# A change to a kernel

A Trainium2 kernel in Tile. Each change is traced through the code before it is run; then its result is given, and at the end why.

## The inputs

From the reference program:

~~~python
D_MODEL = 1024
BATCH = 1
SEQ = 2048
DEPTH = 1
CTX_LEN = 256
GRID_W = 64
D_FOURIER = 512
N_FOURIER_GROUPS = 4
FOURIER_GROUP = D_FOURIER // N_FOURIER_GROUPS
D_RET = 512
N_RET_HEADS = 4
RET_HEAD_DIM = D_RET // N_RET_HEADS
D_MIX = D_FOURIER + D_RET
IN_SPLITS = (D_FOURIER, 2 * D_FOURIER, 2 * D_FOURIER + D_RET,
             2 * D_FOURIER + 2 * D_RET, 2 * D_FOURIER + 3 * D_RET)
D_IN = 2 * D_FOURIER + 4 * D_RET
RET_CHUNK = 128
ROPE_BASE = 10000.0
QK_SCALE = RET_HEAD_DIM ** -0.5
EPS = 1e-6
kernel_name = "hymba_fnet_retnet_prefix_dit_block"
_drawn_inputs = setup_inputs
def setup_inputs(seed: int = 0) -> dict:
    key = jax.random.key(seed)
    ks = jax.random.split(key, 16)
    n = jax.random.normal
    base_gamma = 1.0 - 2.0 ** (-5.0 - np.arange(N_RET_HEADS, dtype=np.float32))
    base_logit = jnp.asarray(np.log(base_gamma / (1.0 - base_gamma)), jnp.float32)
    return {
        "x": n(ks[0], (BATCH, SEQ, D_MODEL), jnp.float32),
        "c": n(ks[1], (BATCH, D_MODEL), jnp.float32),
        "ctx": n(ks[2], (BATCH, CTX_LEN, D_MODEL), jnp.float32),
        "c_ctx": n(ks[3], (D_MODEL,), jnp.float32),
        "w_ada": n(ks[4], (DEPTH, D_MODEL, 3 * D_MODEL), jnp.float32) * (0.5 * D_MODEL ** -0.5),
        "b_ada": n(ks[5], (DEPTH, 3 * D_MODEL), jnp.float32) * 0.01,
        "g_pre": 1.0 + 0.02 * n(ks[6], (DEPTH, D_MODEL), jnp.float32),
        "g_post": 1.0 + 0.02 * n(ks[7], (DEPTH, D_MODEL), jnp.float32),
        "w_in": n(ks[8], (DEPTH, D_MODEL, D_IN), jnp.float32) * D_MODEL ** -0.5,
        "w_fourier": n(ks[9], (DEPTH, N_FOURIER_GROUPS, FOURIER_GROUP, FOURIER_GROUP), jnp.float32) * FOURIER_GROUP ** -0.5,
        "decay_logit": base_logit[None, None, :] + 0.05 * n(ks[10], (DEPTH, 2, N_RET_HEADS), jnp.float32),
        "ret_gn_gain": 1.0 + 0.02 * n(ks[11], (DEPTH, D_RET), jnp.float32),
        "w_out": n(ks[12], (DEPTH, D_MIX, D_MODEL), jnp.float32) * D_MIX ** -0.5,
    }
def setup_inputs(seed=0):
    import zlib
    import numpy as np
    out = dict(_drawn_inputs(seed))
    spreads = {}
    factors = {'b_ada': 4.183, 'g_pre': 5.489, 'g_post': 8.0, 'ret_gn_gain': 8.0}
    for name, (base, spread) in spreads.items():
        noise = np.random.default_rng([zlib.crc32(name.encode()), seed]).standard_normal(out[name].shape)
        drawn = base * np.exp(spread * noise) if base else spread * noise
        out[name] = __import__('jax').numpy.asarray(drawn.astype(out[name].dtype))
    for name, factor in factors.items():
        out[name] = (out[name] * factor).astype(out[name].dtype)
    return out
~~~

## The kernel

This version passes the check below. Parts that the changes do not touch are left out, as marked.

~~~python
import math
from contextlib import ExitStack
import numpy as np
import concourse.bass as bass
import concourse.tile as tile
from concourse import mybir
from concourse._compat import with_exitstack
F32 = mybir.dt.float32
F32R = mybir.dt.float32r
AF = mybir.ActivationFunctionType
ALU = mybir.AluOpType
P = 128
# ... lines 13 to 16 left out
NH = 4
NCH = SEQ // P
NT = SEQ // 256
# ... lines 20 to 23 left out
def hymba_kernel(ctx: ExitStack, tc: tile.TileContext, a: dict, out: bass.AP):
    nc = tc.nc
    cst = ctx.enter_context(tc.tile_pool(name="cst", bufs=1))
    units = ctx.enter_context(tc.tile_pool(name="units", bufs=20))
    w4 = ctx.enter_context(tc.tile_pool(name="w4", bufs=4))
    w2 = ctx.enter_context(tc.tile_pool(name="w2", bufs=16))
    w1 = ctx.enter_context(tc.tile_pool(name="w1", bufs=2))
# ... lines 31 to 35 left out
        return units.tile(shape, dt, tag="unit", name=name)
    def wk(shape, name, dt=F32):
        return w2.tile(shape, dt, tag="w2", name=name)
    def ps(name, shape=(P, 512)):
        return psp.tile(list(shape), F32, tag="ps", name=name)
    def lo_of(dst, src, hi):
        nc.vector.tensor_tensor(out=dst, in0=src, in1=hi.bitcast(F32), op=ALU.subtract)
    def tt(dst, x, y, op):
        nc.vector.tensor_tensor(out=dst, in0=x, in1=y, op=op)
# ... lines 45 to 67 left out
    def x_load_k(t):
        xks = []
        for b in range(2):
            xks.append(w4.tile([P, DM], F32, tag="w4", name="xk"))
# ... lines 72 to 87 left out
    def x_norm_mul(xt, rstd):
        pr = prs.pop(0)
# ... lines 90 to 98 left out
    def h_split(xt, nm, part=None, hl=None):
# ... lines 100 to 102 left out
        nc.scalar.copy(hl[0][:, ks, :], xt[:, ks, :])
# ... lines 104 to 107 left out
    def w_split(wu, kt, raw, gain=None, eng=nc.vector, part=(0, 1)):
        hi, lo = wu[kt // 2][:, 0, kt % 2, :], wu[kt // 2][:, 1, kt % 2, :]
        if 0 in part:
            if gain is None:
                nc.scalar.copy(hi, raw)
# ... lines 113 to 116 left out
        if gain is None:
            eng.tensor_tensor(out=lo, in0=raw, in1=hi.bitcast(F32), op=ALU.subtract)
        else:
            nc.vector.scalar_tensor_tensor(out=lo, in0=raw, scalar=gain, in1=hi.bitcast(F32),
                                           op0=ALU.mult, op1=ALU.subtract)
# ... lines 122 to 132 left out
        cs = w1.tile([P, 3, 64], F32, tag="cs", name="cs")
        nc.sync.dma_start(out=cs, in_=a["rot"][c])
        return cs
    def rotary(src, cs, eng=nc.gpsimd):
        ra = wk([P, NH, P], "ka")
        rb = wk([P, NH, 2, 64], "kb")
        s4 = src.rearrange("p (h a f) -> p h a f", h=NH, a=2)
        tt(ra.rearrange("p h (a f) -> p (h a) f", a=2), src.rearrange("p (h f) -> p h f", f=64),
           cs[:, 0, :].unsqueeze(1).to_broadcast([P, 2 * NH, 64]), ALU.mult)
        tt(rb, s4[:, :, ::-1, :], cs[:, 1:3, :].unsqueeze(1).to_broadcast([P, NH, 2, 64]),
           ALU.mult)
        eng.tensor_tensor(out=ra, in0=ra, in1=rb.rearrange("p h a f -> p h (a f)"), op=ALU.add)
        return ra
# ... lines 146 to 163 left out
    def kv_operands(kr, v):
        ks = [wk([P, NH, P], n, F32R) for n in ("khi", "klo")]
        nc.scalar.copy(ks[0], kr)
        lo_of(ks[1], kr, ks[0])
        vs = []
        for j in range(2):
# ... lines 170 to 176 left out
            nc.scalar.copy(hi, t)
# ... lines 178 to 205 left out
    def x0_sq(i, q, on_dve=False):
# ... lines 207 to 209 left out
        if on_dve:
            tt(o, x, x, ALU.mult)
        else:
            nc.scalar.activation(o, x, AF.Square)
    def x0_add(i, x, y, n=2):
        s_ = sq0[i]
        tt(s_[:, x:x + n], s_[:, x:x + n], s_[:, y:y + n], ALU.add)
# ... lines 217 to 227 left out
    def x0_rows(rstd):
# ... lines 229 to 232 left out
        rb.append(pr)
    def x0_copy(i):
        r = wk([P, 256], "prs")
        nc.scalar.copy(r, rb[i])
        rb[i] = r
# ... lines 238 to 242 left out
    def load_raw(kt, behind=None):
        raws[kt] = w4.tile([P, 2, 512], F32, tag="w4", name="wraw")
# ... lines 245 to 253 left out
    def ada_rows(kt):
# ... lines 255 to 261 left out
        nc.scalar.copy(arows[kt], pg)
    def ada_cols(kt):
        pm = ps("pm", (P, 2, 2))
        rows, m = arows.pop(kt), m_all[kt]
# ... lines 266 to 271 left out
    def w_hi(kt, js=(0, 1)):
        for j in js:
            wu = (wk_u, wv_u)[j]
            nc.scalar.copy(wu[kt // 2][:, 0, kt % 2, :], raws[kt][:, j, :])
    def w_lo(kt, eng, js=(0, 1)):
        raw = raws[kt]
        for j in js:
            wu = (wk_u, wv_u)[j]
            hi, lo = wu[kt // 2][:, 0, kt % 2, :], wu[kt // 2][:, 1, kt % 2, :]
            eng.tensor_tensor(out=lo, in0=raw[:, j, :], in1=hi.bitcast(F32), op=ALU.subtract)
    def mod_z(i, kt):
        z = xt0[i][:, kt, :]
        nc.vector.scalar_tensor_tensor(out=z, in0=z, scalar=m_all[kt][:, 1 - i, 1:2], in1=rb[i],
# ... lines 285 to 291 left out
    def mod_lo(i, kt):
        z, sh = xt0[i][:, kt, :], m_all[kt][:, 1 - i, 0:1]
        hi, lo = hl0[i][0][:, kt, :].bitcast(F32), hl0[i][1][:, kt, :]
        nc.vector.scalar_tensor_tensor(out=lo, in0=z, scalar=sh, in1=hi, op0=ALU.add,
                                       op1=ALU.subtract)
# ... lines 297 to 334 left out
    def silu_c():
# ... lines 336 to 339 left out
        tt(csil, csil, c_col.rearrange("p (v k) -> p v k", v=2), ALU.mult)
# ... lines 341 to 363 left out
    def x_prep(t):
        xt, rstd = x_tiles.pop(t)
# ... lines 366 to 376 left out
    def ctx_states():
        Sb = st2.tile([P, NH, P], F32, tag="S", name="Sb")
        kb0 = None
        for b in range(2):
            pf, pb = kv_products(*ckv[b])
            Sn = st2.tile([P, NH, P], F32, tag="S", name="Sf")
            if b == 0:
                nc.scalar.copy(flat(Sn), pf)
                kb0 = wk([P, 512], "kb0")
                nc.scalar.copy(kb0, pb)
            else:
                scan(Sn, state["Sf"], pf, 0)
                kb1 = wk([P, NH, P], "kb1")
                nc.scalar.copy(flat(kb1), pb)
# ... lines 391 to 393 left out
    def kv_tail1(c, kr, v, kf, kb):
# ... lines 395 to 398 left out
        nc.scalar.copy(kT, pt)
        nc.sync.dma_start(out=d_st[c][:, 0, :], in_=kT)
    def kv_tail2(c, kr, v, kf, kb):
# ... lines 402 to 408 left out
        for j in range(2):
            nc.scalar.copy(kbs[:, 2 * j:2 * j + 2, :], pkv[j][:, :, 1, :])
# ... lines 411 to 422 left out
    def hl_split(dst, x):
        nc.scalar.copy(dst[:, 0], x)
        lo_of(dst[:, 1], x, dst[:, 0])
    def h_comb(t):
        a11, a12, a21, a22 = hraw.pop(t)
        A = hcs[t] = {}
        s1, s2 = wk([P, 4, P], "hs1"), wk([P, 4, P], "hs2")
        for n in ("A11", "A12", "S2"):
            A[n] = w4.tile([P, 2, 4, P], F32R, tag="w4", name=n)
# ... lines 432 to 434 left out
        hl_split(A["A11"], a11)
        hl_split(A["A12"], a12)
        tt(s1, a21, a22, ALU.add)
        tt(s2, s1, a11, ALU.subtract)
        hl_split(A["S2"], s2)
        hl_split(A["S1"], s1)
        hl_split(A["A22"], a22)
        tt(a21, a11, a21, ALU.subtract)
        hl_split(A["S3"], a21)
        tt(a12, a12, s2, ALU.subtract)
        hl_split(A["S4"], a12)
    Bw = {}
    def b_load(src, i):
        raw = w4.tile([P, 2, 512], F32, tag="w4", name="braw")
        nc.sync.dma_start(out=raw, in_=src[i])
        return raw
    def b_split(n, i, raw):
        if i == 0:
            Bw[n] = [unit([P, 2, 2, 512], F32R, f"{n}{j}") for j in range(2)]
        hl_split(Bw[n][i], raw)
# ... lines 455 to 464 left out
    def b_late(n):
        Bw[n] = [unit([P, 2, 2, 512], F32R, f"{n}{j}") for j in range(2)]
        for i in range(2):
            for k in range(2):
                x = wk([P, 512], "braw")
                nc.sync.dma_start(out=x, in_=b_src(n)[i][:, k])
                nc.scalar.copy(Bw[n][i][:, 0, k], x)
                lo_of(Bw[n][i][:, 1, k], x, Bw[n][i][:, 0, k])
    def t_ops(which, i):
# ... lines 474 to 480 left out
        for n, x, y, d in (("T1", b12, b11, b11), ("T3", b22, b12, b12), ("T2", b22, b11, b22),
                           ("T4", b21, b22, b21)):
            tt(d, x, y, ALU.subtract)
            nc.sync.dma_start(out=d_t[which][n][i], in_=d)
    def wq_op(u):
        raw = w4.tile([P, 2, 512], F32, tag="w4", name="wraw")
        nc.sync.dma_start(out=raw, in_=a["w_in"][u * 256:(u + 1) * 256, 1024:1536]
                          .rearrange("(k p) n -> p k n", p=P))
        hi = w4.tile([P, 2, 512], F32R, tag="w4", name="wqh")
        nc.scalar.copy(hi, raw)
        nc.sync.dma_start(out=d_wq[u][:, 0], in_=hi.bitcast(F32))
        lo = w4.tile([P, 2, 512], F32R, tag="w4", name="wql")
# ... lines 493 to 508 left out
    def v_of(p2, c):
        v = wk([P, NH, P], "v")
        nc.scalar.copy(flat(v), p2)
# ... lines 512 to 519 left out
    def first_tile():
# ... lines 521 to 524 left out
        for j in range(KT):
            w_split(wr_u, j, wr_raw[j], eng=gp_ if j in (1, 3) else nc.vector,
                    part=(0, 1) if j > 1 else (1,))
            if j in (0, 1, 3, 4):
                b = j // 3
                kv = wk([P, NH, P], "vc" if j in (1, 4) else "kc")
                nc.scalar.copy(flat(kv), (pv if j in (1, 4) else pk)[b])
# ... lines 532 to 551 left out
        xt = x_tiles.pop(1)[0]
# ... lines 553 to 567 left out
    rb, pk, pv = [], [], []
# ... lines 569 to 579 left out
    with tc.manual_schedule(engines={ENG.PE, ENG.DVE, ENG.Activation, ENG.Pool, ENG.SP}):
# ... lines 581 to 664 left out
        x_stats(2, xk2.pop())
    def gate_acc(kt):
        wa = w4.tile([P, DM], F32, tag="w4", name="wag")
# ... lines 668 to 683 left out
    def gate_fin():
        ones = gfs[0]
        for j in range(2):
# ... lines 687 to 690 left out
            tt(bg_, pg, bg_, ALU.add)
            tt(GG[:, js], bg_, gp, ALU.mult)
# ... lines 693 to 710 left out
    for t in range(1, NT - 1):
        hi, lo = hls.pop(t)
# ... lines 713 to 731 left out
    hi, lo = hls.pop(NT - 1)
# ... lines 733 to 766 left out
    def two(dst, x, y, sign):
        nc.vector.scalar_tensor_tensor(out=dst, in0=x, scalar=2.0, in1=y, op0=ALU.mult,
                                       op1=ALU.add if sign > 0 else ALU.subtract)
# ... lines 770 to 772 left out
    def copy_of(src, n):
        d = wk([P, 512], n)
        nc.scalar.copy(d, src)
        return d
    fgs = {}
    def fg_T(t, b):
        x, c = fgs.pop((t, b)), FB[t][b]
# ... lines 780 to 782 left out
        if t == NT - 1:
            for g in range(4):
                nc.scalar.activation(sg[g][:, c * P:(c + 1) * P], pt[:, g * P:(g + 1) * P], AF.Silu)
# ... lines 786 to 789 left out
    def fg_sum(t, b, x, y):
        fgs[t, b] = wk([P, 512], "fg")
        tt(fgs[t, b], x, y, ALU.add)
    def f_second(j, c21):
        tt(blk(j + 8), blk(j), c21, ALU.subtract)
        tt(blk(j), blk(j), c21, ALU.add)
    def f_tile(t):
        A, j = hcs.pop(t), FB[t][0]
        X = ps("pX")
        product(X, A["A11"], Bw["B11"], True)
# ... lines 800 to 804 left out
        tt(blk(j), Y, p1, ALU.add)
# ... lines 806 to 810 left out
        if t == NT - 1:
# ... lines 812 to 816 left out
            tt(p4, p4, X, ALU.add)
# ... lines 818 to 837 left out
    def butterfly(t):
        i = t // 4
        if t % 4 == 1 or t % 4 == 3:
            j = i if t % 4 == 1 else i + 2
            tt(blk(j + 4), blk(j), blk(j + 4), ALU.subtract)
            two(blk(j), blk(j), blk(j + 4), -1)
        if t % 4 == 3:
            tt(blk(i + 2), blk(i), blk(i + 2), ALU.subtract)
            two(blk(i), blk(i), blk(i + 2), -1)
            tt(blk(10 + i), blk(10 + i), blk(14 + i), ALU.subtract)
# ... lines 848 to 851 left out
    def put(u, i, src):
        nc.scalar.copy(u[:, 0, i, :], src)
# ... lines 854 to 861 left out
    def ops_pair(r):
# ... lines 863 to 872 left out
        for i, op in enumerate((ALU.add, ALU.subtract)):
            for j, (x0, d) in enumerate(((p0, ta), (q0, tb))):
                t = wk([P, 512], "bt")
                tt(t, blk(x0), d, op)
# ... lines 877 to 892 left out
    def fold_wf(ccs, wfa):
        weo.append(unit([P, 2, 2, 4, P], F32R, "weo"))
        for i, dst in enumerate((weo[0][:, 0], weo[0][:, 1])):
# ... lines 896 to 898 left out
            nc.scalar.copy(dst[:, 0], p3)
            lo_of(dst[:, 1], p3, dst[:, 0])
    def cls_T(r, g):
# ... lines 902 to 917 left out
        nc.scalar.copy(th, pt)
        lo_of(tl, pt, th)
        return th, tl
    def cls_y(r, T, g):
# ... lines 922 to 924 left out
        for dst, wm, cs in ((pp[:, :n], weo[0][:, 0], slice(0, n)),
                           (pq, weo[0][:, 1], slice(256, 512))):
# ... lines 927 to 930 left out
        nc.scalar.copy(p_sb[:, :n], pp[:, :n])
# ... lines 932 to 934 left out
        if r:
            tt(y12[:, 0], p_sb[:, :256], pq, ALU.subtract)
            tt(y12[:, 1], p_sb[:, :256], pq, ALU.add)
            y4 = y12.rearrange("p s (r m) -> p s r m", r=2)
            s4 = sg[g].rearrange("p (m r e) -> p r m e", r=2, e=8)
            gate(s4[:, :, :, r], y4[:, 0])
            gate(s4[:, ::-1, ::-1, 8 - r], y4[:, 1])
        else:
            for i, op in enumerate((ALU.subtract, ALU.add)):
                tt(y12[:, i, 0:128], p_sb[:, 0:128], pq[:, 128:256], op)
                tt(y12[:, i, 128:255], p_sb[:, 129:256], pq[:, 1:128], op)
            s16 = sg[g].rearrange("p (m e) -> p m e", e=16)
            s8 = sg[g].rearrange("p (m e) -> p m e", e=8)
            gate(s16[:, :, 4], y12[:, 0, 0:128])
            gate(s16[:, ::-1, 12], y12[:, 1, 0:128])
            gate(s8[:, 0:129:128, 0], p_sb[:, 128:257:128])
            gate(s8[:, 1:128, 0], y12[:, 0, 128:255])
            gate(s8[:, 129:256, 0][:, ::-1], y12[:, 1, 128:255])
    chunks = {}
    class Chunk:
        pass
    def chunk(c):
        return chunks.setdefault(c, Chunk())
    qh, qr = {}, {}
    def q_load(c, own=False):
        if own:
            u = unit([P, 2, KT, P], F32R, "qh")
            qh[c] = [u[:, 0], u[:, 1]]
        else:
            qh[c] = [w4.tile([P, KT, P], F32R, tag="w4", name="qh") for _ in range(2)]
        for i in range(2):
            nc.sync.dma_start(out=qh[c][i].bitcast(F32),
                              in_=d_hl[c // 2][:, i, :, c % 2 * P:c % 2 * P + P])
        qh[c].append(cs_load(c))
    def q_prep():
        for u in range(4):
            wq_u.append(unit([P, 2, 2, 512], F32R, f"wq{u}"))
            nc.sync.dma_start(out=wq_u[u].bitcast(F32), in_=d_wq[u])
        q_load(NCH - 1)
        load_tab(0)
        wfs.extend(load_wf())
        q_load(NCH - 2)
    def q_T(c):
        x = qr.pop(c)
        pt = ps("pqT")
        for h in range(NH):
            nc.tensor.transpose(pt[:, h * P:(h + 1) * P], x[:, h, :], ident)
        qT = wk([P, 512], "qTs")
        nc.scalar.copy(qT, pt)
        nc.scalar.dma_start(out=d_q[c], in_=qT)
    def q_all():
        for c in range(NCH - 1, -1, -1):
            p1 = ps("pq")
            hi, lo, cs = qh.pop(c)
            for kt in range(KT):
                proj_kt(p1, hi, lo, slice(0, P), wq_u, kt, kt == 0, kt == KT - 1)
                if kt == KT - 1:
                    qr[c] = rotary(p1, cs, nc.vector)
                    if c > 1:
                        q_load(c - 2, c == 2)
                if kt == 7 and c + 1 in qr:
                    q_T(c + 1)
                if kt % 2:
                    yield 1
        yield 0
        q_T(0)
    q_gen = q_all()
    def fill(n):
        for _ in range(n):
            next(q_gen, 0)
    def load_sd(c):
        ch = chunk(c)
        ch.sd = unit([P, 4, NH, P], F32, f"sd{c}")
        nc.sync.dma_start(out=ch.sd.rearrange("p s h d -> p s (h d)"), in_=d_st[c])
    qr_u = []
    def load_q(c):
        ch = chunk(c)
        t = qr_u[0][:, c % 2]
        ch.qT = t.rearrange("p (h n) -> p h n", h=NH)
        nc.sync.dma_start(out=t, in_=d_q[c])
    def load_rg(c):
        ch = chunk(c)
        t = qr_u[0][:, 2 + c % 2]
        ch.rg = t.rearrange("p (h d) -> p h d", h=NH)
        nc.sync.dma_start(out=t, in_=d_rg[c])
# ... lines 1020 to 1030 stand in the diff
        mk = wk([P, NH, P], "mk")
        tt(mk, psc.rearrange("p (h n) -> p h n", h=NH), dec[0][:, 0], ALU.mult)
        yield
        Sb = state["Sb"]
        if c > 0:
            Sn = st2.tile([P, NH, P], F32, tag="S", name="Sb")
            scan(Sn, Sb, flat(sd[:, 3]), NH)
            state["Sb"] = Sn
        yield
        po = ps("po")
        bs = sml.tile([P, NH, 6], F32, tag="bs", name="bs")
        mv = sml.tile([P, NH, 2], F32, tag="mv", name="mv")
        for h in range(NH):
            o = po[:, h * P:(h + 1) * P]
            mm(o, qd[0][:, h, :], sd[:, 2, h, :], start=True, stop=False)
            mm(o, qd[1][:, h, :], Sb[:, h, :], start=False, stop=False)
            mm(o, mk[:, h, :], sd[:, 1, h, :], start=False, stop=True)
        o3 = po.rearrange("p (h d) -> p h d", h=NH)
        for h in range(NH):
            nc.vector.bn_stats(out=bs[:, h, :], in_=o3[:, h, :])
        for h in range(NH):
            nc.vector.bn_aggr(out=mv[:, h, :], in_=bs[:, h, :])
        rs = sml.tile([P, NH], F32, tag="grs", name="grs")
        nb = sml.tile([P, NH], F32, tag="gnb", name="gnb")
        rsqrt(rs, mv[:, :, 1], NH, 1.0)
        yield
        nc.vector.scalar_tensor_tensor(out=nb, in0=mv[:, :, 0], scalar=-1.0, in1=rs,
                                       op0=ALU.mult, op1=ALU.mult)
        on = mk
        for h in range(NH):
            nc.scalar.activation(on[:, h, :], o3[:, h, :], AF.Identity,
                                 bias=nb[:, h:h + 1], scale=rs[:, h:h + 1])
        nc.gpsimd.tensor_tensor(out=on, in0=on, in1=ch.rg, op=ALU.mult)
        yield
        pt = ps("pyT")
        for h in range(NH):
            nc.tensor.transpose(pt[:, h * P:(h + 1) * P], on[:, h, :], ident)
        ch.yT = pt.rearrange("p (h n) -> p h n", h=NH)
        yield
    oA, yfs = {}, {}
    def load_yf(p):
        yfs[p] = w4.tile([P, 2, 4, P], F32, tag="w4", name="yf")
        for i in range(2):
            nc.sync.dma_start(out=yfs[p][:, i], in_=d_yf[2 * p + 1 - i])
# ... lines 1075 to 1081 stand in the diff
        hl_split(A["A12"], r)
        A["s4"] = wk([P, 4, P], "os4")
# ... lines 1084 to 1091 stand in the diff
        hl_split(A["S2"], y[:, 0])
        u = unit([P, 2, 2, 4, P], F32R, "oS3")
        A["S3"], A["S4"] = u[:, 0], u[:, 1]
        hl_split(A["S3"], s3)
        u = unit([P, 2, 2, 4, P], F32R, "oS1")
        A["S1"], A["A22"] = u[:, 0], u[:, 1]
        hl_split(A["S1"], y[:, 1])
        hl_split(A["A22"], r)
        s4 = A.pop("s4")
        tt(s4, s4, y[:, 1], ALU.subtract)
        hl_split(A["S4"], s4)
    def o_sq(ss, j, x):
        nc.scalar.activation(dec[0][:, 3].rearrange("p h n -> p (h n)"), x, AF.Square,
                             scale=1.0 / 32.0, accum_out=ss[:, j:j + 1])
    def fin_x(c):
        xo = [wk([P, 512], "xo") for _ in range(2)]
        for j in range(2):
            nc.sync.dma_start(out=xo[j], in_=a["x"][c * P:(c + 1) * P, j * 512:(j + 1) * 512])
        return xo
    def fin_r(ss):
        s1 = sml.tile([P, 1], F32, tag="s1", name="s1")
        r1 = sml.tile([P, 1], F32, tag="r1", name="r1")
        nc.gpsimd.tensor_scalar(out=s1, in0=ss[:, 1:2], scalar1=ss[:, 0:1], scalar2=EPS,
                                op0=ALU.add, op1=ALU.add)
        nc.gpsimd.tensor_tensor(out=r1, in0=s1, in1=mhalf[:, :1], op=ALU.pow)
        return r1
    def fin_s(c, xs, r1, xo):
        for j in range(2):
            js = slice(j * 512, (j + 1) * 512)
            t = wk([P, 512], "t") if j == 0 and c % 2 == 0 else xs[j]
            nc.vector.scalar_tensor_tensor(out=t, in0=xs[j], scalar=r1, in1=GG[:, js],
                                           op0=ALU.mult, op1=ALU.mult)
            nc.gpsimd.tensor_tensor(out=xo[j], in0=xo[j], in1=t, op=ALU.add)
            nc.sync.dma_start(out=out[c * P:(c + 1) * P, js], in_=xo[j])
    tabs = {}
    order_f = [2, 1, 5, 0]
    d_yf = drm.tile([NCH, P, 4, P], F32, name="d_yf")
    def spill(g):
        nc.sync.dma_start(out=d_yf[:, :, g, :].rearrange("c p n -> p c n"),
                          in_=sg[g].rearrange("p (c n) -> p c n", c=NCH))
    rets = {}
    bg = []
    def pull(n):
        while n > 0 and bg:
            if next(bg[0], 0) == 0:
                bg.pop(0)
            else:
                n -= 1
    def gen1(g):
        for _ in g:
            yield 1
    def load_tab(k):
        tabs[order_f[k]] = load_table(k)
    wq_u, wfs, last, sg, Wo = [], [], {}, [], {}
    def wo_steps():
        seq = [(n, kt) for n in ("B11", "B21", "T2", "T1", "T3", "B22", "T4") for kt in range(4)]
        raws = {}
        def load(n, kt):
            raws[n, kt] = wk([P, 512], "wor")
            src = quarter("w_out", 0, int(n[1]) - 1, int(n[2]) - 1) if n[0] == "B" else d_t[1][n]
            nc.sync.dma_start(out=raws[n, kt],
                              in_=src[kt // 2, :, kt % 2])
        for x in seq[:4]:
            load(*x)
        yield 1
        for i, (n, kt) in enumerate(seq):
            if kt == 0:
                Wo[n] = []
            if kt % 2 == 0:
                Wo[n].append(unit([P, 2, 2, 512], F32R, f"o{n}{kt}"))
            if i + 4 < len(seq):
                load(*seq[i + 4])
            w_split(Wo[n], kt, raws.pop((n, kt)), gains[4 + kt] if n in ("B21", "B22") else None)
            yield 1
    def fg_tiles():
        for g in range(4):
            sg.append(unit([P, SEQ], F32, f"sg{g}"))
            for c in FB[NT - 1]:
                s_ = slice((c - 7) * P, c * P)
                nc.sync.dma_start(out=sg[g][:, s_], in_=d_sg[g][:, s_])
    with tc.manual_schedule(engines={ENG.PE}):
        for t in range(NT):
            f_tile(t)
    N1 = NCH - 1
    HP = NT - 1
    with tc.manual_schedule(engines={ENG.PE, ENG.DVE, ENG.Activation, ENG.Pool, ENG.SP}):
        X, Z, A = last["X"], last["Z"], last["A"]
        product(Z, A["S1"], Bw["T1"], True)
        p5 = copy_of(Z, "p5")
        product(Z, A["S4"], Bw["B22"], False)
        fg_sum(NT - 1, 1, X, p5)
        fg_sum(NT - 1, 0, Z, last["u2"])
        bg.append(gen1(ops_pair(2)))
        pull(2)
        fill(4)
        fg_tiles()
        fg_T(NT - 1, 1)
        fg_T(NT - 1, 0)
        pull(9)
        fill(2)
        fold_wf(*wfs)
        fill(2)
        load_tab(1)
        def T(k, g):
            return cls_T(order_f[k], g)
        def Y(k, g, t):
            cls_y(order_f[k], t, g)
        pend = []
        for k in range(4):
            if k == 0:
                bg.append(gen1(ops_pair(1)))
            if k == 1:
                bg.append(gen1(ops_pair(5)))
                load_tab(2)
            if k == 2:
                bg.append(gen1(ops_even()))
                bg.append(wo_steps())
                load_tab(3)
            for g in range(4):
                pend.append((k, g, T(k, g)))
                fill(2)
                if len(pend) > 1:
                    Y(*pend.pop(0))
                if k == 3 and g > 1:
                    spill(g - 2)
                if k == 3 and g == 2:
                    load_sd(N1)
                    qr_u.append(unit([P, 4, 512], F32, "qr"))
                    load_q(N1)
# ... lines 1221 to 1230 stand in the diff
        next(ra)
# ... lines 1232 to 1268 stand in the diff
        pull(99)
    carry = {}
    def pair_step(p):
# ... lines 1272 to 1281 stand in the diff
        def more(n=2):
            if p == HP:
                fill(n)
# ... lines 1285 to 1296 stand in the diff
        go(ra)
        tt(p1, Y, p1, ALU.add)
        if p:
            o_A11(p - 1)
        o_sq(ss[0], 0, p1)
        more()
        go(ra)
        product(X, A["S2"], Wo["T2"], False)
# ... lines 1305 to 1320 stand in the diff
                load_rg(c)
        if p:
            o_a(p - 1)
# ... lines 1324 to 1332 stand in the diff
        o_sq(ss[0], 1, u2)
        ya = fin_r(ss[0])
        go(rb_)
        if p == 0:
            fin_s(1, (p1, u2), ya, xa)
        product(X, A["A22"], Wo["T4"], False)
        if p:
            o_b(p - 1)
        if p > 1:
            load_yf(p - 2)
        o_sq(ss[1], 0, X)
        yb = fin_r(ss[1])
        xb = fin_x(2 * p)
        if p:
            carry["fin"] = (lambda: fin_s(2 * p + 1, (p1, u2), ya, xa),
                            lambda: fin_s(2 * p, (X, p5), yb, xb))
            return
        t = [wk([P, 512], "t"), p5]
        for j, x in enumerate((X, p5)):
            tt(t[j], x, GG[:, j * 512:(j + 1) * 512], ALU.mult)
        for j in range(2):
            nc.vector.scalar_tensor_tensor(out=xb[j], in0=t[j], scalar=yb, in1=xb[j],
                                           op0=ALU.mult, op1=ALU.add)
            nc.sync.dma_start(out=out[0:P, j * 512:(j + 1) * 512], in_=xb[j])
    with tc.manual_schedule(engines={ENG.PE, ENG.DVE, ENG.Activation, ENG.Pool}):
        for p in range(HP, -1, -1):
            pair_step(p)
def _tables():
    d = {}
    d["ident"] = np.eye(P)
    m = np.arange(P)[:, None]
    n = np.arange(P)[None, :]
    idx = np.zeros((P, 4, P))
    idx[:, 0] = np.maximum(n - m, 0)
    idx[:, 1] = np.maximum(m - n, 0)
    idx[:, 2] = n + 1
    idx[:, 3] = P - n
    d["idx"] = idx
    d["cidx"] = np.stack([P - 1 - np.arange(P), np.arange(P), np.arange(P) + 1, P - np.arange(P)], 1)
    ph = 2 * np.pi * np.outer(np.arange(P), np.arange(P)) / P
    d["ccs"] = np.stack([np.cos(ph), np.sin(ph)], 1) / 512.0
    inv = (np.float32(10000.0) ** (-np.arange(32, dtype=np.float32) / np.float32(32))).astype(np.float64)
    tok = np.arange(SEQ)
    ar = (tok // 64)[:, None] * inv[None, :]
    ac = (tok % 64)[:, None] * inv[None, :]
    an = np.concatenate([ar, ac], 1)
    cos, sin = np.cos(an), np.sin(an)
    d["rot"] = np.stack([cos, -sin, sin], 1).reshape(NCH, P, 3, 64)
    def ang(nn, ll):
        return 2 * np.pi * ((nn[:, None] * ll[None, :]) % SEQ) / SEQ
    n128, m128 = np.arange(P), 16 * np.arange(128)
    tabs = []
    for r in (2, 1, 5):
        cols = []
        for q in (r, r + 8):
            th = ang(n128, m128 + q)
            cols += [np.cos(th), np.sin(th), -np.sin(th), np.cos(th)]
        tabs.append(np.concatenate(cols, 1))
    th = ang(n128, m128 + 4)
    cols = [np.cos(th), np.sin(th), -np.sin(th), np.cos(th)]
    for n in (n128, n128 + P):
        cols += [np.cos(ang(n, 8 * np.arange(129))), np.sin(ang(n, 8 * np.arange(1, 128)))]
    tabs.append(np.concatenate(cols, 1))
    t = np.stack(tabs).astype(np.float32).reshape(4, P, 1, 4, 256)
    hi = (((t.view(np.uint32) + 0x800) >> 12) << 12).view(np.float32)
    d["tabs"] = np.concatenate([hi, t - hi], 2)
    return {k: np.ascontiguousarray(v.astype(np.float32)) for k, v in d.items()}
def _layouts(i):
    d = {}
    x, cx = i["x"][0], i["ctx"][0]
    d["x"] = x
    d["ctx"] = cx
    d["xT"] = x.reshape(NT, 256, KT, P).transpose(0, 3, 2, 1)
    d["ctxT"] = cx.reshape(1, 256, KT, P).transpose(0, 3, 2, 1)
    def col(v):
        return v.reshape(-1, P).T
    b2 = i["b_ada"][0][:2 * DM].reshape(2, KT, P).transpose(2, 1, 0).reshape(P, 2 * KT)
    d["vec"] = np.concatenate([b2, col(i["g_pre"][0]), col(i["c"][0]), col(i["c_ctx"]),
                               col(i["ret_gn_gain"][0]), np.tile(np.eye(32, 2, dtype=np.float32), (4, 1))], 1)
    wa = i["w_ada"][0]
# ... lines 1413 to 1418 left out
    w = i["w_in"][0].copy()
# ... lines 1420 to 1441 left out
~~~

## The check

Each version is built for the chip and then run in the instruction-level simulator with its race detector on. The run must end, and the outputs must be finite and agree with the reference within bounds. A version can fail by a data race, a semaphore race, a deadlock, NaN or inf, wrong values, a read of memory that it has not written, or a refusal by the build. The simulator fills memory that was never written with NaN and refuses most reads of bytes that still belong to an earlier tile. Tile gives a tile its slot at its first write; tiles of one tag take their slots in the order in which the code first writes them, while other ready work may be reordered; a deadlock over slots is found when the kernel is built. The race detector takes semaphore waits and drains, with what follows from them, as order. Queue order serves between TensorE's matmuls and transposes, except in the row-tile case below; on another engine it does not order a compute instruction's write after an earlier compute instruction's read, whatever the distance. It also counts as data races, when nothing orders them, two engines on one PSUM bank and 32-partition quadrant, reads included; two matmuls from different row tiles of one tiling mode into one bank and quadrant; and two Pool instructions in which different Q7 cores both read or both write the same 16 partitions, the cores being counted from each operand's start partition. A wait on an engine's compute instruction covers its earlier compute instructions. Most reads of SBUF or PSUM bytes last written under another tensor's name are refused, padding included.

## Change 1, to the kernel above

~~~diff
--- before.py
+++ after.py
@@ -1020,11 +1020,12 @@
     dec = []
     def retention(c):
         ch = chunks[c]
-        sd, qT = ch.sd, ch.qT
+        qT = ch.qT
         qd = [wk([P, NH, P], n) for n in ("qfT", "qbT")]
         for i, dst in enumerate(qd):
             tt(dst, qT, dec[0][:, 1 + i], ALU.mult)
         yield
+        sd = ch.sd
         psc = ps("psc")
         for h in range(NH):
             mm(psc[:, h * P:(h + 1) * P], sd[:, 0, h, :], qT[:, h, :], start=True, stop=True)
@@ -1075,7 +1076,10 @@
     def o_A11(p):
         A = oA[p] = {}
         A["A11"] = w4.tile([P, 2, 4, P], F32R, tag="w4", name="A11")
-        hl_split(A["A11"], yfs[p][:, 0])
+        y = yfs[p]
+        hl_split(A["A11"], y[:, 0])
+        A["s3"] = wk([P, 4, P], "os3")
+        tt(A["s3"], y[:, 0], y[:, 1], ALU.subtract)
     def o_a(p):
         A, y, r = oA[p], yfs[p], chunks.pop(2 * p + 1).yT
         A["A12"] = w4.tile([P, 2, 4, P], F32R, tag="w4", name="A12")
@@ -1084,8 +1088,7 @@
         tt(A["s4"], r, y[:, 0], ALU.add)
     def o_b(p):
         A, y, r = oA[p], yfs.pop(p), chunks.pop(2 * p).yT
-        s3 = wk([P, 4, P], "os3")
-        tt(s3, y[:, 0], y[:, 1], ALU.subtract)
+        s3 = A.pop("s3")
         tt(y[:, 1], r, y[:, 1], ALU.add)
         tt(y[:, 0], y[:, 1], y[:, 0], ALU.subtract)
         A["S2"] = w4.tile([P, 2, 4, P], F32R, tag="w4", name="S2")
@@ -1221,10 +1224,9 @@
                     dec.append(unit([P, 4, NH, P], F32, "dec"))
                     nc.sync.dma_start(out=dec[0][:, 0:3], in_=d_dec)
                 pull(2)
+        load_sd(N1 - 1)
+        load_rg(N1)
         load_q(N1 - 1)
-        load_rg(N1)
-        load_sd(N1 - 1)
-        load_rg(N1 - 1)
         ra, rb_ = retention(N1), retention(N1 - 1)
         fill(2)
         Y(*pend.pop(0))
@@ -1232,37 +1234,41 @@
         fill(2)
         next(ra)
         next(ra)
-        next(rb_)
         pull(1)
         fill(2)
-        spill(2)
-        next(rb_)
         next(ra)
         next(rb_)
+        load_sd(N1 - 2)
         fill(2)
+        spill(2)
+        load_rg(N1 - 1)
         next(ra)
+        next(rb_)
         next(rb_)
         pull(2)
         fill(2)
         next(rb_)
         next(ra)
+        load_sd(N1 - 3)
+        pull(1)
+        fill(2)
+        next(rb_)
         spill(3)
-        pull(2)
+        pull(1)
+        load_q(N1 - 2)
         fill(2)
         next(rb_)
         pull(2)
-        fill(4)
-        yfs[HP] = w4.tile([P, 2, 4, P], F32, tag="w4", name="yf")
-        for g in range(4):
-            nc.scalar.copy(yfs[HP][:, ::-1, g, :], sg[g][:, (N1 - 1) * P:].rearrange(
-                "p (b n) -> p b n", b=2))
+        load_q(N1 - 3)
+        fill(2)
+        load_yf(HP)
         for c in (N1 - 2, N1 - 3):
-            load_sd(c)
-            load_q(c)
             load_rg(c)
+        pull(2)
+        fill(2)
         o_A11(HP)
-        pull(2)
-        fill(4)
+        pull(1)
+        fill(2)
         o_a(HP)
         o_b(HP)
         load_yf(HP - 1)
@@ -1272,10 +1278,10 @@
         A = oA.pop(p)
         ca, cb = 2 * p - 1, 2 * p - 2
         if p == HP:
-            carry["ra"] = retention(ca)
-            next(carry["ra"])
-        ra = carry.pop("ra", iter(()))
-        rb_ = retention(cb) if p else iter(())
+            for n, c in (("ra", ca), ("rb", cb)):
+                carry[n] = retention(c)
+                next(carry[n])
+        ra, rb_ = (carry.pop(n, iter(())) for n in ("ra", "rb"))
         fa, fb = carry.pop("fin", (lambda: None, lambda: None))
         def go(r):
             next(r, 0)
@@ -1285,12 +1291,14 @@
         ss = [sml.tile([P, 2], F32, tag=f"oss{i}", name="oss") for i in range(2)]
         X = ps("pX")
         product(X, A["A11"], Wo["B11"], True)
-        fa()
-        go(rb_)
         p1 = copy_of(X, "p1")
         more()
         go(ra)
         go(rb_)
+        if p > 1:
+            for c in (ca - 2, cb - 2):
+                load_q(c)
+        fa()
         Y = ps("pY")
         product(Y, A["A12"], Wo["B21"], True)
         fb()
@@ -1305,16 +1313,21 @@
         go(ra)
         go(rb_)
         u2 = copy_of(X, "u2")
+        if p > 1:
+            carry["ra"] = retention(ca - 2)
+            next(carry["ra"])
         more()
         go(rb_)
         if p > 1:
             for c in (ca - 2, cb - 2):
                 load_sd(c)
-                load_q(c)
         Z = ps("pZ")
         product(Z, A["S1"], Wo["T1"], True)
         go(rb_)
         p5 = copy_of(Z, "p5")
+        if p > 1:
+            carry["rb"] = retention(cb - 2)
+            next(carry["rb"])
         go(ra)
         if p > 1:
             for c in (ca - 2, cb - 2):
@@ -1324,9 +1337,6 @@
         product(X, A["S3"], Wo["T3"], False)
         tt(p5, X, p5, ALU.add)
         o_sq(ss[1], 1, p5)
-        if p > 1:
-            carry["ra"] = retention(ca - 2)
-            next(carry["ra"])
         xa = fin_x(2 * p + 1)
         product(Z, A["S4"], Wo["B22"], False)
         tt(u2, Z, u2, ALU.add)
~~~

### Trace

1. Hunks in order.
 - `retention`: `sd = ch.sd` moves behind the first yield.
 - `o_A11`/`o_b`: the `os3` tile (tag w2) and its subtraction move from `o_b` to `o_A11`, held in `A["s3"]`.
 - Before `ra`: load order changes and `load_rg(N1 - 1)` moves later.
 - Tail of the big block: generator steps, fills, pulls, spills and loads are re-spaced; the sg-to-yf copies become `load_yf(HP)`.
 - `pair_step`: both retentions are carried in with one step done; `load_q`, `fa()` and the carried first steps move. Tags touched include unit (20), w2 (16), w4 (4), `qr_u` quarters, S tiles, ps.

2. Does each retention still find its attributes? Step 1 needs `ch.qT`, step 2 `ch.sd`, step 5 `ch.rg`. For 15, `load_q(N1)` and `load_sd(N1)` run at k==3, g==2, and `load_rg(N1)` before `ra`. For 14, `load_sd`, `load_q` precede `ra`, and `load_rg(N1 - 1)` stands before the third `next(rb_)`, ahead of step 5. For 13 and 12 all three come before `pair_step(7)`. Inside a pair, `load_q(ca-2)` and `load_q(cb-2)` stand before both carried first steps, and `load_sd` precedes the next pair's step 2. No name is missing.

3. Step counts. Tail, `ra`: 1 printed, then 2, 3, 4, 5, 6. `rb_`: 1 after ra4, 2 and 3 after ra5, 4, 5, 6. In a pair, `ra` starts at 1 and gets 2, 3, 4, 5, 6; `rb_` starts at 1 and gets 2, 3, 4, 5, 6, since one leading `go(rb_)` was removed. Step 6 sets `yT` before `o_a` and `o_b` pop it.

4. Do quarters of `qr_u[0]` get overwritten too early? Quarter 1 holds q15, read in ra1 and ra2; `load_q(13)` comes after ra6. Quarter 0 holds q14, read in rb1 and rb2; `load_q(12)` comes after rb6. Quarter 3 (rg15) is read in ra5 and quarter 2 (rg14) in rb5; `load_rg(13)`, `load_rg(12)` follow both. In pair p=7, `load_q(11)` and `load_q(10)` follow `go(ra)`, `go(rb_)`, which are step 2 of 13 and 12, the last readers of qT. The writes follow the reads in code, so Tile's tracked WAR waits order them.

5. The running state `Sb`: ra3, ra4, rb3, rb4 in the tail. In a pair the order is ra3, ra4, ra5, rb3, rb4, and the next pair's step 3 comes later. The chain descends 15, 14, 13, and each old S tile has its last matmul before the second next S write, so even two S slots suffice.

6. Is `load_yf(7)` the same data as the removed copies? It reads `d_yf[15]` into `[:, 0]` and `d_yf[14]` into `[:, 1]`. The old copy reversed blocks 14 and 15 over g, the same result. All of `d_yf` must be written: spill(0) and spill(1) in the k==3 loop, spill(2), spill(3) in the tail after the last `Y`, all ahead of `load_yf(HP)`. `d_yf` is a tile of `drm`, so the DMA read waits for the completion of the four writes. The Trainium skill's DMA page says the queue alone would not order them; the tracked semaphore does.

7. Does the early `os3` change values? `o_A11` reads y0 and y1 before `o_b` rewrites either; `o_a` reads y0 only. `A.pop("s3")` keeps the same value. In the HP case `load_yf(HP)` precedes `o_A11(HP)`.

8. Units: can `load_sd(13)` or `load_sd(12)` on the ordered SP stream wait for a slot freed only later? The old copies kept all four sg tiles to the yf point. Now sg0 and sg1 end at their spills. At `load_sd(13)` sd15 has finished at ra4, so the set is sg2, sg3, sd14, sd13: four against the old six at most. At `load_sd(12)`: sg3, sd13, sd12. After spill(3) only two sd remain.

9. Pulls now total 10 before `o_a` rather than 9, which can advance `wo_steps`. At the old yf point, 7 pulls coexisted with four sg. Three further pulls open at most two Wo units, beside two sd: four again. Afterwards the final set is Wo 14, dec, qr, two sd, oS3, oS1 = 20, as before. With wq_u's four and the own-unit qh0 still live that would be 25, and `pull(99)` precedes the last fills; so some fills must sit in omitted code (q work needs 64 yields, printed fills give 60). Fill totals at `load_yf(HP)` (56) and at `o_a` (60) equal the old ones, so wq_u and the qh tiles end where they did. The own-unit qh0 is then also open before the old yf point, so it is in the comparison.

10. w4: yf at fill 56 as before, A11 now at 58, A12 at 60. A11, A12, S2, yf make four at the end. In a pair A11(p-1) follows the product reading A11(p). No new w4 tile exists.

11. w2 in a middle pair. Start: qf/qb of both (4), old p1, u2, p5 (3), xa, xb (4) = 11. p1: 12; mk of ra: 13; mk of rb: 14. `fa()` allocates nothing for an odd chunk and frees 4: 10. `fb()` takes `t`: 11, then falls to 7. os3: 8; ra4 frees 2: 6; u2: 7; carried ra: 9; rb4 frees 2: 7; p5: 8; carried rb: 10; ra6 frees mk: 9; os4: 10; xa: 12; rb6: 11; os3 and os4 end: 9; xb: 11. The peak of 14 fits 16, and the cycle closes on 11. In the tail, rb1 now follows ra4, so the retentions overlap less; `os3` comes after both mk tiles have ended.

12. PSUM: carried first steps use none. Before `fb()` the banks are old X, X, psc, psc and Y, as before. In the tail po of 14 beside pyT of 15 across `fill(2)` is two banks, the same as two pyT tiles later. ps depth is omitted, but no larger group appears.

13. Closures and ends. The `fin` lambdas capture p1, u2, xa, none rebound by the new loops. At p=1 nothing is carried, so p=0 takes `iter(())` twice. At p=2 the carried chunks are 1 and 0. `d_q[11]`, `d_q[10]` are written by `q_T` far before `pair_step(7)`; `d_q[1]`, `d_q[0]` are loaded at p=2, after `more()` at p=7 has drained the generator. The moved vector ops keep their operands and engines, with no Pool instruction added.

14. Weighing: no fault was found. The riskiest new access is `load_yf(HP)` reading `d_yf`, closed by `spill(3)` standing before it on a tracked tile. The residual risk is slot pressure in units, w2 or ps behind omitted lines. The forecast is a pass.

Verdict before the run: it passes the check (chance of passing: 88 in 100).

### Result

The version passed the check.

## Why change 1 passed

A near version deadlocked:

~~~text
DeadlockException: Deadlock detected!
Tile oT30_6164 (needed by I-6167, InstTensorCopy from kernel.py::112) is waiting for a slot of tag 'unit' of pool 'units' (bufs=20); all of that tag's slots are held by dec_5832, oB110_5515, oB112_5569, oB210_5641, oB212_5695, oT10_5916, oT12_6107, oT20_5772, oT22_5838, qr_5830, sd12_6162, sd13_6054, sg0_4819, sg1_4822, sg2_4825, sg3_4828, wq0_4676, wq1_4678, wq2_4680, wq3_4682.
Tile cs_6190 (needed by I-6191, InstDMACopy from kernel.py::134) is waiting for a slot of tag 'cs' (without tag= or offset=, a tile's tag is its name) of pool 'w1' (bufs=2); all of that tag's slots are held by cs_5983, cs_6077.
[cut]
~~~

From that version to this one:

~~~diff
--- before.py
+++ after.py
@@ -1254,6 +1254,6 @@
         fill(2)
         next(rb_)
+        spill(3)
         pull(1)
-        spill(3)
         load_q(N1 - 2)
         fill(2)
@@ -1262,13 +1262,12 @@
         load_q(N1 - 3)
         fill(2)
-        yfs[HP] = w4.tile([P, 2, 4, P], F32, tag="w4", name="yf")
-        for g in range(4):
-            nc.scalar.copy(yfs[HP][:, ::-1, g, :], sg[g][:, (N1 - 1) * P:].rearrange(
-                "p (b n) -> p b n", b=2))
+        load_yf(HP)
         for c in (N1 - 2, N1 - 3):
             load_rg(c)
+        pull(2)
+        fill(2)
         o_A11(HP)
-        pull(2)
-        fill(4)
+        pull(1)
+        fill(2)
         o_a(HP)
         o_b(HP)
~~~

The tightest resource is the `unit` pool with 20 slots. In the near version all four `sg` tiles are still read by `nc.scalar.copy(yfs[HP][:, ::-1, g, :], ...)`, so the spills alone cannot free them.

The message counts eight Wo tiles, `dec`, `qr`, two `sd`, four `sg` and four `wq`: 20. `oT30_6164` is requested directly after `sd12_6162`, in the `pull(1)` behind `load_sd(N1 - 3)`. Its first write, I-6167, is placed by the message at line 112, which is `nc.scalar.copy(hi, raw)` in `w_split`. That stands before the `sg` copies on Activation, whose order `tc.manual_schedule` likely keeps. The copies that would free `sg` thus sit behind the write that needs a slot. The `cs_6190` wait is likely a consequence, since q work stops too.

`load_yf(HP)` reads `d_yf` instead, so each `sg` ends at its spill. `spill(0)`, `spill(1)` and `spill(2)` precede this pull: three slots are free, and `oT30` makes 18. The data agree, because `load_yf` puts `d_yf[15]` and `d_yf[14]` where the reversed copy put them.

The deciding rule, a slot held until the tile's last accessor, comes from the message and from Tile's release rule.

On a chip. No chip run of this version is shown, and a pass in the simulator leaves that open.

The trace in hindsight. The forecast was right. Step 8 decided it: "Now sg0 and sg1 end at their spills", with only `sg3` left at `load_sd(12)`.

Step 9 is false in "so some fills must sit in omitted code". Three printed `more()` calls in `pair_step(7)` add six, giving 66 calls: 64 for the yields in the loop, one for `yield 0` and one that runs `q_T(0)`. The wq tiles therefore stay live past `o_a`. The 25 is avoided because Tensor work in that pair can release `wq0` to `wq3` and `qh0` while later unit writes wait; that order is likely, not shown by a message.

The pass settles the doubts about units, w2 and ps. Steps 9, 12 and 14 leaned on left-out lines or undisclosed depth.

To carry over. When a change replaces late reads of large tiles by a reload from DRAM, or the reverse, list the pool's holders at each new tile's first write and, where they hold all of that tag's slots, check that at least one holder's last access does not stand or wait behind that write.
